# A change to a kernel

A Trainium2 kernel in Tile. Each change is traced through the code before it is run; then its result is given, and at the end why.

## The inputs

From the reference program:

~~~python
D_MODEL = 1024
BATCH = 1
SEQ = 512
DEPTH = 1
D_MIX = D_MODEL
D_RNN = D_MIX // 2
RNN_BLOCKS = 8
RNN_BW = D_RNN // RNN_BLOCKS
CONV_W = 4
RG_C = 8.0
D_ATT = D_MIX - D_RNN
HEAD_DIM = 64
N_HEADS = D_ATT // HEAD_DIM
Q_BLOCK = 128
D_FF = 2816
N_IN = 2 * D_RNN + 3 * D_ATT
EPS = 1e-6
kernel_name = "hybrid_rglru_stickbreaking_macaron"
_drawn_inputs = setup_inputs
def setup_inputs(seed: int = 0) -> dict:
    key = jax.random.key(seed)
    ks = jax.random.split(key, 24)
    f32 = jnp.float32
    def nrm(k, shape, scale):
        return jax.random.normal(k, shape, f32) * scale
    def gain(k, n):
        return 1.0 + 0.02 * jax.random.normal(k, (DEPTH, n), f32)
    a_base = jax.random.uniform(ks[13], (DEPTH, D_RNN), f32, 0.9, 0.999)
    s = a_base ** (1.0 / RG_C)
    rg_lambda = jnp.log(s) - jnp.log1p(-s)
    return {
        "x": nrm(ks[0], (BATCH, SEQ, D_MODEL), 1.0),
        "ffn1_norm": gain(ks[1], D_MODEL),
        "ffn1_w_gate": nrm(ks[2], (DEPTH, D_MODEL, D_FF), D_MODEL ** -0.5),
        "ffn1_w_up": nrm(ks[3], (DEPTH, D_MODEL, D_FF), D_MODEL ** -0.5),
        "ffn1_w_down": nrm(ks[4], (DEPTH, D_FF, D_MODEL), D_FF ** -0.5),
        "mix_norm": gain(ks[5], D_MODEL),
        "w_in": nrm(ks[6], (DEPTH, D_MODEL, N_IN), D_MODEL ** -0.5),
        "conv_w": nrm(ks[7], (DEPTH, CONV_W, D_RNN), CONV_W ** -0.5),
        "conv_b": nrm(ks[8], (DEPTH, D_RNN), 0.01),
        "rg_w_a": nrm(ks[9], (DEPTH, RNN_BLOCKS, RNN_BW, RNN_BW), RNN_BW ** -0.5),
        "rg_b_a": nrm(ks[10], (DEPTH, D_RNN), 0.01),
        "rg_w_x": nrm(ks[11], (DEPTH, RNN_BLOCKS, RNN_BW, RNN_BW), RNN_BW ** -0.5),
        "rg_b_x": nrm(ks[12], (DEPTH, D_RNN), 0.01),
        "rg_lambda": rg_lambda,
        "q_norm": gain(ks[14], HEAD_DIM),
        "k_norm": gain(ks[15], HEAD_DIM),
        "rnn_out_norm": gain(ks[16], D_RNN),
        "attn_out_norm": gain(ks[17], D_ATT),
        "w_out": nrm(ks[18], (DEPTH, D_MIX, D_MODEL), D_MIX ** -0.5),
        "ffn2_norm": gain(ks[19], D_MODEL),
        "ffn2_w_gate": nrm(ks[20], (DEPTH, D_MODEL, D_FF), D_MODEL ** -0.5),
        "ffn2_w_up": nrm(ks[21], (DEPTH, D_MODEL, D_FF), D_MODEL ** -0.5),
        "ffn2_w_down": nrm(ks[22], (DEPTH, D_FF, D_MODEL), D_FF ** -0.5),
    }
def setup_inputs(seed=0):
    import zlib
    import numpy as np
    out = dict(_drawn_inputs(seed))
    spreads = {}
    factors = {'ffn1_norm': 5.355,
     'mix_norm': 2.892,
     'rg_b_a': 64.0,
     'rg_b_x': 64.0,
     'q_norm': 8.0,
     'k_norm': 8.0,
     'rnn_out_norm': 133.124,
     'attn_out_norm': 137.052,
     'ffn2_norm': 30.559,
     'conv_b': 6.765}
    for name, (base, spread) in spreads.items():
        noise = np.random.default_rng([zlib.crc32(name.encode()), seed]).standard_normal(out[name].shape)
        drawn = base * np.exp(spread * noise) if base else spread * noise
        out[name] = __import__('jax').numpy.asarray(drawn.astype(out[name].dtype))
    for name, factor in factors.items():
        out[name] = (out[name] * factor).astype(out[name].dtype)
    return out
~~~

## The kernel

This version passes the check below. Parts that the changes do not touch are left out, as marked.

~~~python
from contextlib import ExitStack, nullcontext
import concourse.bass as bass
import concourse.tile as tile
from concourse import mybir
from concourse.masks import make_identity
from concourse._compat import with_exitstack
F32 = mybir.dt.float32
F32R = mybir.dt.float32r
BF16 = mybir.dt.bfloat16
AF = mybir.ActivationFunctionType
ALU = mybir.AluOpType
PSUM = bass.MemoryType.PSUM
P = 128
T = 512
D = 1024
KD = D // P
DFF = 2816
NF = DFF // P
DR = 512
NJ = DR // P
NB = T // P
HD = 64
NH = 8
EPS = 1e-6
RG_C = 8.0
PLAIN = 6
CHUNKS = [6, 6, 6, 4]
TH = T // 2
BETWEEN = (0, 2, 4, 6, 8, 10, 11, 12)
WARM = 9
STEPS = "ZFZFZWZFWZWFZWZPWZFWZWZPWZFWZWPWFCWFPCCSCR"
C_G1, C_GM, C_G2 = 0, 8, 16
C_CW, C_CB, C_BA, C_BX, C_LAM = 24, 40, 44, 48, 52
C_RN, C_AN, C_QN, C_KN = 56, 60, 64, 65
NVEC = 66
# ... lines 36 to 52 left out
):
    nc = tc.nc
    const = ctx.enter_context(tc.tile_pool(name="const", bufs=1))
    wpool = ctx.enter_context(tc.tile_pool(name="wpool", bufs=3))
    xpool = ctx.enter_context(tc.tile_pool(name="xpool", bufs=1))
    stat = ctx.enter_context(tc.tile_pool(name="stat", bufs=2))
    banks = {}
    def psum(name, **tags):
        if banks:
            banks.pop("stack").close()
        banks["stack"] = ExitStack()
        banks["pool"] = banks["stack"].enter_context(
            tc.tile_pool(name=f"ps_{name}", bufs=1, space=PSUM, reuse_waits="tile")
        )
        banks["tags"] = tags
    def f32(ap):
        return ap.bitcast(F32)
    def bank(name, tag="b"):
        return banks["pool"].tile([P, T], F32, tag=tag, name=name, bufs=banks["tags"][tag])
    mhalf = const.tile([P, 8], F32, tag="mhalf", name="mhalf")
    nc.vector.memset(mhalf, -0.5)
    vec = const.tile([P, NVEC], F32, tag="vec", name="vec")
    nc.scalar.dma_start(vec, vecs)
    warm = const.tile([P, 8], F32, tag="warm", name="warm")
    nc.scalar.activation(warm, mhalf, AF.Sigmoid)
    ones = const.tile([P, P], F32, tag="ones", name="ones")
    nc.vector.memset(ones, 1.0)
    ident = const.tile([P, P], F32, tag="ident", name="ident")
    make_identity(nc, ident)
    fut = const.tile([P, P], F32, tag="fut", name="fut")
# ... lines 83 to 87 left out
    for src, n in ((ident, "ident_b"), (fut, "fut_b")):
        t = const.tile([P, 2, P], BF16, tag=n, name=n)
        for half in range(2):
            for to in range(2):
                nc.vector.tensor_copy(t[to * HD : (to + 1) * HD, half, :], src[half * HD : (half + 1) * HD, :])
        halves_b.append(t)
    ident_b, fut_b = halves_b
    x = [xpool.tile([P, T], F32, tag=f"x{k}", name=f"x{k}") for k in range(KD)]
    def weights(src, name, n=KD * P, rows=1):
        raw = wpool.tile([P, n], F32, tag="wr", name=f"r_{name}")
        nc.sync.dma_start(raw if rows == 1 else raw.rearrange("p (k m) -> p k m", k=rows), src)
        return parts(raw, name, n)
    def parts(raw, name, n):
        hi = wpool.tile([P, n], F32R, tag="wh", name=f"h_{name}", bufs=4)
        nc.scalar.copy(hi, raw)
        lo = wpool.tile([P, n], F32R, tag="wl", name=f"l_{name}", bufs=4)
        nc.vector.tensor_sub(lo, raw, f32(hi))
        return hi, lo
    def weights_early(*args):
        with tc.high_priority(offset=200):
            return weights(*args)
    def mm3(out_, wh, wl, ah, al, start, stop):
        nc.tensor.matmul(out_, wh, ah, start=start, stop=False)
        nc.tensor.matmul(out_, wh, al, start=False, stop=False)
        return nc.tensor.matmul(out_, wl, ah, start=False, stop=stop)
    class Normed:
        def __init__(self, name):
            self.name = name
            self.h, self.l = {}, {}
            self.acc = None
        def add(self, xk, gain, j):
            n = self.name
            h = xpool.tile([P, T], F32R, tag="xh", name=f"xh_{n}{j}", bufs=8)
            high = nc.scalar.activation(h, xk, AF.Copy, scale=gain)
            l = xpool.tile([P, T], F32R, tag="xl", name=f"xl_{n}{j}", bufs=8)
            nc.vector.scalar_tensor_tensor(
                l, xk, gain, f32(h), op0=ALU.mult, op1=ALU.subtract
            )
            self.h[j], self.l[j] = h, l
            return high
        def square(self, xk, j, engine=None):
            n = self.name
            if self.acc is None:
                self.acc = stat.tile([P, T], F32, tag="sqa", name=f"sqa_{n}", bufs=1)
                nc.scalar.activation(self.acc, xk, AF.Square)
            else:
                sq = stat.tile([P, T], F32, tag="sq", name=f"sq_{n}{j}")
                nc.scalar.activation(sq, xk, AF.Square)
                (engine or nc.gpsimd).tensor_add(self.acc, self.acc, sq)
        def rsqrt(self, dim, tag="y"):
            n = self.name
            pt = self.pt = bank(f"pst_{n}", tag)
            for b in range(NB):
                self.summed = nc.tensor.matmul(
                    pt[:, b : b + 1],
                    self.acc[:, b * P : (b + 1) * P],
                    ones[:, 0:1],
                    start=True,
                    stop=True,
                )
            m = stat.tile([P, NB], F32, tag="m", name=f"m_{n}")
            nc.vector.tensor_scalar(
                m, pt[:, 0:NB], 1.0 / dim, EPS, op0=ALU.mult, op1=ALU.add
            )
            r = stat.tile([P, NB], F32, tag="r", name=f"r_{n}")
            nc.gpsimd.tensor_tensor(r, m, mhalf[:, 0:NB], op=ALU.pow)
            self.r = r
        def spread(self, same=False):
            n, r = self.name, self.r
            pt = self.pt if same else bank(f"psr_{n}", "y")
            for b in range(NB):
                self.spreading = nc.tensor.transpose(
                    pt[:, b * P : (b + 1) * P], r[:, b : b + 1].to_broadcast([P, P]), ident
                )
            rb = stat.tile([P, T], F32, tag="rb", name=f"rb_{n}", bufs=1)
            nc.scalar.copy(rb, pt)
            self.rb = rb
    B11, B21, B22, T1, T2, T3, T4 = range(7)
    def ffn(name, xn, wg, wu, wd, first, done):
        def products(f, between=None, tag="b"):
            n = f"{name}{f}"
            c = f % 2 * KD * P
            gh, gl = weights(wg[f // 2][:, c : c + KD * P], f"g{n}")
            uh, ul = weights(wu[f // 2][:, c : c + KD * P], f"u{n}")
            pg, pu = (bank(f"{p}{n}", tag) for p in ("pg", "pu"))
            each = ((pg, gh, gl), (pu, uh, ul))
            order = [(e, k) for e in each for k in range(KD)]
            if f == 0:
                order = [(e, k) for k in range(KD) for e in each]
            for i, ((pt, wh, wl), k) in enumerate(order):
                s = slice(k * P, (k + 1) * P)
                mm3(pt, wh[:, s], wl[:, s], xn.h[k], xn.l[k], k == 0, k == KD - 1)
                if between and i == KD - 1:
                    between()
            return pg, pu
        if first:
            ahead = first()
            ahead.append(products(len(ahead), tag="y"))
        else:
            ahead = [products(0), products(1)]
            xn.rsqrt(D)
            ahead.append(products(len(ahead), xn.spread, "y"))
        rb = xn.rb
        with tc.tile_pool(name=f"ffn_{name}", bufs=1, reuse_waits="tile") as fp:
            def flat(ap):
                return ap.rearrange("p c t -> p (c t)")
            def pair_tiles(p):
                n = f"{name}{p}"
                g = fp.tile([P, 4, TH], F32, tag="g", name=f"gg{n}", bufs=2)
                u = fp.tile([P, 4, TH], F32, tag="u", name=f"uu{n}")
                return g, u
            def split(u, p, i):
                n = f"{name}{p}"
                h = fp.tile([P, 2, T], F32R, tag=f"hh{i}", name=f"hh{n}")
                l = fp.tile([P, 2, T], F32R, tag=f"hl{i}", name=f"hl{n}")
                for t in range(2):
                    src = flat(u[:, 2 * t : 2 * t + 2, :])
                    nc.scalar.copy(h[:, t, :], src)
                    nc.vector.tensor_sub(l[:, t, :], src, f32(h[:, t, :]))
                return [(h[:, t, :], l[:, t, :]) for t in range(2)]
            def plain(p, i):
                g, u = pair_tiles(p)
                for t in range(2):
                    f = 2 * p + t
                    if f == len(ahead):
                        ahead.append(products(f))
                    gg, uu = flat(g[:, 2 * t : 2 * t + 2, :]), flat(u[:, 2 * t : 2 * t + 2, :])
                    pg, pu = ahead[f]
                    nc.vector.tensor_mul(gg, pg, rb)
                    nc.scalar.activation(gg, gg, AF.Silu)
                    nc.vector.tensor_mul(uu, pu, rb)
                    last = nc.vector.tensor_mul(uu, uu, gg)
                    if f < PLAIN - 2:
                        plain.last = last
                return split(u, p, i)
            held = {}
            def operands():
                extra = [6]
                def tiles(n):
                    if extra[0]:
                        extra[0] -= 1
                        i = extra[0]
                        return [fp.tile([P, 2, TH], F32R, tag=f"x{c}{i}", name=f"x{c}_{n}") for c in "hl"]
                    return [
                        xpool.tile([P, 2, TH], F32R, tag=f"x{c}", name=f"x{c}_{n}", bufs=8) for c in "hl"
                    ]
                for k in range(KD // 2):
                    n = f"s{name}{k}"
                    b = fp.tile([P, 8, TH], F32, tag="b", name=f"b{n}")
                    for kk, o in ((2 * k, b[:, 0:2, :][:, ::-1, :]), (2 * k + 1, b[:, 2:4, :])):
                        h, l = (f32(p[kk]).rearrange("p (c t) -> p c t", c=2) for p in (xn.h, xn.l))
                        nc.vector.tensor_add(o, h, l)
                        nc.vector.tensor_mul(o, o, rb.rearrange("p (c t) -> p c t", c=2))
                    nc.vector.tensor_sub(
                        b[:, 4:8:2, :], b[:, 1:4:2, :], b[:, 0:1, :].to_broadcast([P, 2, TH])
                    )
                    for o, t, m in ((5, 4, 3), (7, 5, 2)):
                        nc.vector.scalar_tensor_tensor(
                            b[:, o, :], b[:, t, :], -1.0, b[:, m, :], op0=ALU.mult, op1=ALU.subtract
                        )
                    for s in (B11, B22, T2, T4):
                        if s == T4 and k % 2:
                            h, l, o = *operands.last, 1
                        else:
                            h, l = tiles(f"{n}_{s}")
                            o = 0
                        w = 1 if s == T4 else 2
                        if w == 1:
                            operands.last = h, l
                        src = b[:, s + 1 : s + 1 + w, :]
                        nc.scalar.copy(h[:, o : o + w, :], src)
                        nc.vector.tensor_sub(l[:, o : o + w, :], src, f32(h[:, o : o + w, :]))
                        for i in range(w):
                            held[k, s + i] = h[:, o + i, :], l[:, o + i, :]
            def matrix(w, c, p):
                n = f"{c}{name}{p}"
                q = 4 * P
                raw = fp.tile([P, 4, q], F32, tag="raw", name=f"r{n}", bufs=3)
                nc.sync.dma_start(raw, w[p].rearrange("p (s w) -> p s w", s=4))
                sums = fp.tile([P, 3, q], F32, tag="sums", name=f"s{n}", bufs=2)
                with tc.issue_after(plain.last.ins):
                    nc.vector.tensor_add(sums[:, 1, :], raw[:, 2, :], raw[:, 0, :])
                s1 = raw[:, 0, :]
                nc.vector.tensor_add(s1, s1, raw[:, 1, :])
                nc.vector.tensor_add(sums[:, 0, :], raw[:, 2, :], s1)
                nc.vector.tensor_add(sums[:, 2, :], raw[:, 3, :], sums[:, 0, :])
                groups = [
                    [raw[:, 2:4, :]],
                    [sums[:, 0:1, :], raw[:, 0:1, :]],
                    [sums[:, 1:3, :]],
                    [raw[:, 1:2, :]],
                ]
                ws = []
                def get(group):
                    if group < len(ws):
                        return ws[group]
                    width = sum(a.shape[1] for a in groups[group]) * q
                    hi = wpool.tile([P, width], F32R, tag="wh", name=f"h_{n}{group}", bufs=4)
                    lo = wpool.tile([P, width], F32R, tag="wl", name=f"l_{n}{group}", bufs=4)
                    o = 0
                    for a in groups[group]:
                        a = flat(a)
                        to = slice(o, o + a.shape[1])
                        nc.scalar.copy(hi[:, to], a)
                        nc.vector.tensor_sub(lo[:, to], a, f32(hi[:, to]))
                        o += a.shape[1]
                    ws.append((hi, lo))
                    return hi, lo
                px, py = (bank(f"p{i}{n}", "b")[:, :TH] for i in "xy")
                def product(pt, group, half, b, start):
                    wh, wl = get(group)
                    for k in range(KD // 2):
                        s = slice((half * 4 + k) * P, (half * 4 + k + 1) * P)
                        bh, bl = held[k, b]
                        for i, (l, r) in enumerate(((wh, bh), (wh, bl), (wl, bh))):
                            nc.tensor.matmul(
                                pt, l[:, s], r, start=start and k == 0 and i == 0,
                                stop=k == KD // 2 - 1 and i == 2, skip_group_check=True,
                            )
                return [
                    (px, 0, 0, B11, True), (py, 0, 1, B21, True),
                    (px, 1, 0, T2, False), (py, 1, 1, T1, True),
                    (px, 2, 0, T3, False), (py, 2, 1, B22, False),
                    (px, 3, 0, T4, False),
                ], product
            def fast(p, i, between):
                g, u = pair_tiles(p)
                def keep(o, c):
                    def after(pt):
                        nc.scalar.copy(o[:, c, :], pt)
                    return after
                def add(o, c):
                    def after(pt):
                        nc.vector.tensor_add(o[:, c, :], pt, o[:, c, :])
                    return after
                def last_gate(pt):
                    nc.scalar.activation(g[:, 2, :], pt, AF.Silu, scale=-1.0)
                both = {}
                for c, w, o, end in (("g", wg, g, last_gate), ("u", wu, u, keep(u, 2))):
                    after = [keep(o, 0), add(o, 0), keep(o, 1), keep(o, 3), add(o, 3), add(o, 1), end]
                    steps, product = matrix(w, c, p)
                    both[c] = [(product, *z) for z in zip(steps, after)]
                between = iter(between)
                for z, c in enumerate("g0 g1 u0 u1 g2 g3 u2 u3 g4 g5 u4 g6 u5 u6".split()):
                    if z in BETWEEN:
                        next(between, lambda: None)()
                    product, step, after = both[c[0]][int(c[1])]
                    product(*step)
                    after(step[0])
                    if c == "g5":
                        nc.scalar.activation(flat(g[:, 0:2, :]), flat(g[:, 0:2, :]), AF.Silu)
                        nc.scalar.activation(g[:, 3, :], g[:, 3, :], AF.Silu, scale=-1.0)
                nc.vector.tensor_mul(u[:, 0:2, :], u[:, 0:2, :], g[:, 0:2, :])
                nc.vector.scalar_tensor_tensor(
                    u[:, 2:4, :], u[:, 2:4, :], -1.0, g[:, 2:4, :], op0=ALU.mult, op1=ALU.mult
                )
                return split(u, p, i)
            def down(f0, nf, hs):
                last = f0 + nf == NF
                two = None
                def block(k):
                    nonlocal two
                    n = f"{name}{f0}_{k}"
                    per = 2 if last else 1
                    if k % per == 0:
                        src = wd[k : k + per, :, f0 * P : (f0 + nf) * P].rearrange("k p m -> p k m")
                        two = weights(src, f"d{n}", per * nf * P, per)
                    wh, wl = (w[:, k % per * nf * P : (k % per + 1) * nf * P] for w in two)
                    cuts = (0, 3 * P, T) if last and done is None and k == KD - 1 else (0, T)
                    for t0, t1 in zip(cuts, cuts[1:]):
                        t = slice(t0, t1)
                        pt = bank(f"pd{n}_{t0}", "y")
                        for i in range(nf):
                            s = slice(i * P, (i + 1) * P)
                            mm3(pt[:, t], wh[:, s], wl[:, s], hs[i][0][:, t], hs[i][1][:, t], i == 0, i == nf - 1)
                        nc.vector.scalar_tensor_tensor(
                            x[k][:, t], pt[:, t], 0.5, x[k][:, t], op0=ALU.mult, op1=ALU.add
                        )
                        if last and done is None:
                            nc.sync.dma_start(out[:, k, t], x[k][:, t])
                    if last and done is not None:
                        done(k)
                return [lambda k=k: block(k) for k in range(KD)]
            f0, rest = 0, []
            for nf in CHUNKS:
                hs = []
                for i in range(nf // 2):
                    p = f0 // 2 + i
                    hs += plain(p, i) if 2 * p < PLAIN else fast(p, i, rest)
                    rest = []
                rest = down(f0, nf, hs)
                f0 += nf
                if f0 <= PLAIN or f0 == NF:
                    for step in rest:
                        step()
                    rest = []
                if f0 == PLAIN:
                    operands()
    psum("ffn_a", b=4, y=4)
    pt = bank("warm")
    for _ in range(WARM):
        nc.tensor.matmul(pt[:, :P], ones, ones, start=True, stop=True)
    n1 = Normed("a")
    def first_products():
        with tc.tile_pool(name="first", bufs=1, reuse_waits="tile") as fi:
            ws = [(w, f) for f in range(3) for w in (wg1, wu1)]
            raw, hi, lo, pts = [], [], [], []
            last = None
            for i in range(len(ws)):
                raw.append(fi.tile([P, KD * P], F32, tag=f"wr{i}", name=f"first_r{i}"))
                hi.append(fi.tile([P, KD * P], F32R, tag=f"wh{i}", name=f"first_h{i}"))
                lo.append(fi.tile([P, KD * P], F32R, tag=f"wl{i}", name=f"first_l{i}"))
                pts.append(bank(f"first_p{i}", "by"[i // 4]))
            for kk in range(KD // 2):
                s = slice(2 * kk * P, (2 * kk + 2) * P)
                nc.sync.dma_start(x[2 * kk], xT[:, 2 * kk, :])
                for i, (w, f) in enumerate(ws):
                    nc.sync.dma_start(raw[i][:, s], w[f // 2][:, f % 2 * KD * P :][:, s])
                nc.sync.dma_start(x[2 * kk + 1], xT[:, 2 * kk + 1, :])
            for kk in range(KD // 2):
                s = slice(2 * kk * P, (2 * kk + 2) * P)
                ks = (2 * kk, 2 * kk + 1)
                for k in ks:
                    n1.add(x[k], vec[:, C_G1 + k : C_G1 + k + 1], k)
                    if k == ks[0]:
                        for i in range(len(ws)):
                            if i == 0 or kk == 0 and i % 2 == 0:
                                nc.vector.tensor_copy(hi[i][:, s], raw[i][:, s])
                            else:
                                copied = nc.scalar.copy(hi[i][:, s], raw[i][:, s])
                                last = copied if kk == 1 else last
                        for i in range(len(ws)):
                            nc.vector.tensor_sub(lo[i][:, s], raw[i][:, s], f32(hi[i][:, s]))
                if kk == KD // 2 - 2:
                    with tc.issue_after(last.ins):
                        for k in range(KD):
                            n1.square(x[k], k, nc.vector)
                for k in ks:
# ... lines 426 to 428 left out
                    for wp, xp in ((hi, n1.h), (hi, n1.l), (lo, n1.h)):
                        if k == KD - 1 and wp is lo:
                            n1.spread()
                        for i in range(len(ws)):
                            nc.tensor.matmul(
                                pts[i],
                                wp[i][:, s],
                                xp[k],
                                start=k == 0 and wp is hi and xp is n1.h,
                                stop=k == KD - 1 and wp is lo,
                            )
        return [(pts[i], pts[i + 1]) for i in range(0, len(ws), 2)]
    nm = Normed("m")
    def into(norm, c, squares=True):
        def done(k):
            done.last = norm.add(x[k], vec[:, c + k : c + k + 1], k)
            if squares:
                norm.square(x[k], k)
        return done
# ... lines 448 to 450 left out
    mp = mix.enter_context(tc.tile_pool(name="mix", bufs=2, reuse_waits="tile"))
    lam = vec[:, C_LAM : C_LAM + NJ]
    sm = [mp.tile([P, NJ], F32, tag=f"lam{i}", name=f"lam{i}", bufs=1) for i in range(5)]
    nc.scalar.activation(sm[0], lam, AF.Abs)
    nc.scalar.activation(sm[0], sm[0], AF.Sigmoid, scale=-1.0)
    nc.vector.tensor_scalar(sm[1], sm[0], -1.0, 2.0, op0=ALU.mult, op1=ALU.add)
    nc.vector.reciprocal(sm[1], sm[1])
    nc.vector.tensor_mul(sm[1], sm[1], sm[0])
    nc.vector.tensor_mul(sm[2], sm[1], sm[1])
    nc.vector.tensor_scalar(sm[3], sm[2], 1.0 / 17, 1.0 / 15, op0=ALU.mult, op1=ALU.add)
    for d in (13, 11, 9, 7, 5, 3, 1):
        nc.vector.tensor_mul(sm[3], sm[3], sm[2])
        nc.vector.tensor_scalar_add(sm[3], sm[3], 1.0 / d)
    nc.vector.tensor_mul(sm[3], sm[3], sm[1])
    nc.vector.tensor_scalar(sm[4], lam, -1.0, 0.0, op0=ALU.mult, op1=ALU.max)
    nc.vector.scalar_tensor_tensor(sm[4], sm[3], 2.0, sm[4], op0=ALU.mult, op1=ALU.add)
    half_c = mp.tile([P, NJ], F32, tag="half_c", name="half_c", bufs=1)
    nc.vector.tensor_scalar_mul(half_c, sm[4], RG_C / 2)
    neg_c = mp.tile([P, NJ], F32, tag="neg_c", name="neg_c", bufs=1)
    nc.vector.tensor_scalar_mul(neg_c, sm[4], -RG_C)
    gq = mp.tile([P, 1], F32, tag="gq", name="gq", bufs=1)
    nc.vector.tensor_scalar_mul(gq, vec[:, C_QN : C_QN + 1], HD**-0.5)
    gk = vec[:, C_KN : C_KN + 1]
    def weights_gate():
        raw = wpool.tile([P, NJ * P], F32, tag="wr", name="gate_r")
        nc.sync.dma_start(raw, w_gate)
        hi = rp.tile([P, NJ * P], F32R, tag="gate_h", name="gate_h", bufs=1)
        nc.scalar.copy(hi, raw)
        lo = rp.tile([P, NJ * P], F32R, tag="gate_l", name="gate_l", bufs=1)
        nc.vector.tensor_sub(lo, raw, f32(hi))
        return hi, lo
    def v1(c):
        return vec[:, c : c + 1]
    rnn = ExitStack()
    rp = rnn.enter_context(tc.tile_pool(name="rnn", bufs=1, reuse_waits="tile"))
    tau = rp.tile([P, NJ, T], F32, tag="tau", name="tau")
    dec = rp.tile([P, NJ, T], F32, tag="dec", name="dec")
    ix, gel, conv, box = [], [], [], {}
    def project(j, between=None):
        ws = [weights_early(w_rg[c], f"{n}{j}") for c, n in ((j, "xr"), (NJ + j, "ga"))]
        pts = [bank(f"p{n}{j}", "y" if (j, n) == (0, "ga") else "b") for n in ("xr", "ga")]
        order = [(i, k) for i in range(2) for k in range(KD)]
        if j == 0:
            order = [(i, k) for k in range(KD) for i in range(2)]
        for i, k in order:
            s = slice(k * P, (k + 1) * P)
            (wh, wl), ks = ws[i], [kk for ii, kk in order if ii == i]
            mm3(pts[i], wh[:, s], wl[:, s], nm.h[k], nm.l[k], k == ks[0], k == ks[-1])
            if between and (i, k) == order[KD - 1]:
                between()
        return pts
    def convolve(j, pr, pg):
        xr = rp.tile([P, T + 3], F32, tag="xr", name=f"xr{j}")
        nc.vector.memset(xr[:, 0:3], 0.0)
        nc.vector.tensor_mul(xr[:, 3:], pr, nm.rb)
        g = rp.tile([P, T], F32, tag=f"gel{j}", name=f"gel{j}")
        nc.vector.tensor_mul(g, pg, nm.rb)
        xc = rp.tile([P, T], F32, tag="xc", name=f"xc{j}", bufs=2)
        nc.gpsimd.tensor_scalar(
            xc, xr[:, 3:], v1(C_CW + 3 * NJ + j), v1(C_CB + j), op0=ALU.mult, op1=ALU.add
        )
        for w in range(3):
            nc.vector.scalar_tensor_tensor(
                xc, xr[:, w : w + T], v1(C_CW + w * NJ + j), xc, op0=ALU.mult, op1=ALU.add
            )
        xch = rp.tile([P, T], F32R, tag="xch", name=f"xch{j}", bufs=2)
        nc.scalar.copy(xch, xc)
        xcl = rp.tile([P, T], F32R, tag="xcl", name=f"xcl{j}", bufs=2)
        nc.vector.tensor_sub(xcl, xc, f32(xch))
        conv.append((xc, xch, xcl))
        g2 = rp.tile([P, T], F32, tag="g2", name=f"g2{j}")
        nc.scalar.activation(g2, g, AF.Square)
        k0 = 2.0 * (2.0 / 3.141592653589793) ** 0.5
        engine = nc.vector if j == NJ - 1 else nc.gpsimd
        engine.tensor_scalar(g2, g2, k0 * 0.044715, k0, op0=ALU.mult, op1=ALU.add)
        engine.tensor_mul(g2, g2, g)
        box["gelu"] = nc.scalar.activation(g2, g2, AF.Sigmoid)
        nc.gpsimd.tensor_mul(g, g, g2)
        gel.append(g)
    def gate(j, after=None):
        xc, xch, xcl = conv[j]
        s = slice(j * P, (j + 1) * P)
        pts = [bank(f"pa{j}_{half}", "y") for half in range(2)]
        halves = [slice(half * HD, (half + 1) * HD) for half in range(2)]
        with tc.issue_after(after.ins) if after else nullcontext():
            for n, (w, y) in enumerate(((gate_h, xch), (gate_h, xcl), (gate_l, xch))):
                for pt, rows in zip(pts, halves):
                    box["gated"] = nc.tensor.matmul(pt, w[rows, s], y[rows, :], start=n == 0, stop=n == 2)
        i = rp.tile([P, T], F32, tag=f"ix{j}", name=f"ix{j}")
        for pt, own, other in zip(pts, halves, halves[::-1]):
# ... lines 541 to 544 left out
        with tc.issue_after(box["gelu"].ins):
            box["tanh"] = nc.scalar.activation(tau[:, j, :], dec[:, j, :], AF.Tanh, scale=half_c[:, j : j + 1])
        nc.gpsimd.tensor_mul(i, i, xc)
        ix.append(i)
    yrh, yrl = [], []
    yn = Normed("r")
    def recur():
        with tc.issue_after(box["tanh"].ins):
            for j in range(NJ):
                last = nc.scalar.activation(dec[:, j, :], dec[:, j, :], AF.Exp, scale=neg_c[:, j : j + 1])
        with tc.issue_after(last.ins):
            for j in range(NJ):
# ... lines 557 to 559 left out
        for j in range(NJ):
            nc.vector.tensor_mul(ix[j], ix[j], tau[:, j, :])
            nc.vector.scalar_tensor_tensor(
                ix[j], dec[:, j, :], 1.0, ix[j], op0=ALU.add, op1=ALU.mult
            )
            nc.vector.tensor_tensor_scan(
                tau[:, j, :], dec[:, j, :], ix[j], 0.0, op0=ALU.mult, op1=ALU.add
            )
            nc.vector.tensor_mul(gel[j], gel[j], tau[:, j, :])
            yn.square(gel[j], j, nc.vector)
    def rnn_out():
        yn.spread(same=True)
        for j in range(NJ):
            nc.vector.tensor_mul(gel[j], gel[j], yn.rb)
            h = xpool.tile([P, T], F32R, tag="xh", name=f"yrh{j}", bufs=8)
            nc.scalar.activation(h, gel[j], AF.Copy, scale=v1(C_RN + j))
            l = xpool.tile([P, T], F32R, tag="xl", name=f"yrl{j}", bufs=8)
            nc.vector.scalar_tensor_tensor(
                l, gel[j], v1(C_RN + j), f32(h), op0=ALU.mult, op1=ALU.subtract
            )
            yrh.append(h)
            yrl.append(l)
    def weights_out(k, c, n):
        src = w_out[k : k + n, :, c * DR : (c + 1) * DR].rearrange("k p m -> p k m")
        wh, wl = weights_early(src, f"o{c}_{k}", n * DR, n)
        return [[p[:, i * DR : (i + 1) * DR] for p in (wh, wl)] for i in range(n)]
    qkT = {}
    for n in "qk":
        for p in "hl":
            qkT[n + p] = mp.tile([P, NJ, T], F32R, tag=f"{n}T{p}", name=f"{n}T{p}", bufs=1)
    v = []
    def project_qkv(c, n, between):
        pts = [bank(f"p{n}{b}", "y" if n == "v" and b > 1 else "b") for b in range(NB)]
        done, after = 0, None
        for kk in range(KD // 2):
            wh, wl = (weights if n == "v" and kk == 0 else weights_early)(w_qkv[c, kk], f"{n}{kk}")
            ks = (2 * kk, 2 * kk + 1)
            order = [(k, b) for k in ks for b in range(NB)]
            if kk == KD // 2 - 1 or n == "v" and kk == 0:
                order = [(k, b) for b in range(NB) for k in ks]
            for k, b in order:
                t = slice(b * P, (b + 1) * P)
                s = slice((k % 2) * DR, (k % 2 + 1) * DR)
                with tc.issue_after(after.ins) if after else nullcontext():
                    last = mm3(pts[b], nm.h[k][:, t], nm.l[k][:, t], wh[:, s], wl[:, s], k == 0, k == KD - 1)
                done += 1
                if done in between:
                    after = between[done](last) or after
        return pts
    def heads(ap):
        return ap.rearrange("p (h d) -> p h d", h=NH)
    def norm_heads(n, pts):
        nats = []
        for b in range(NB):
            rb = nm.r[:, b : b + 1]
            sq = rp.tile([P, DR], F32, tag="nsq", name=f"nsq{n}{b}", bufs=1)
            nc.scalar.activation(sq, pts[b], AF.Square, scale=rb)
            m = stat.tile([P, NH], F32, tag="m8", name=f"m8{n}{b}")
            nc.vector.tensor_reduce(m, heads(sq), axis=mybir.AxisListType.X, op=ALU.add)
            nc.vector.tensor_scalar(m, m, 1.0 / HD, EPS, op0=ALU.mult, op1=ALU.add)
            r = stat.tile([P, NH], F32, tag="r8", name=f"r8{n}{b}")
            nc.gpsimd.tensor_tensor(r, m, mhalf, op=ALU.pow)
            tag, bufs = ("nat", 3) if n == "q" else (("xch", "xcl")[b % 2], 2)
            nat = rp.tile([P, DR], F32, tag=tag, name=f"nat{n}{b}", bufs=bufs)
            nc.vector.scalar_tensor_tensor(
# ... lines 625 to 632 left out
        return nats
    def turn(n, nats, blocks=range(NB), after=None):
        for b in blocks:
            nat = nats[b]
            pt = bank(f"pt{n}{b}")
            with tc.issue_after(after.ins) if after else nullcontext():
                for j in range(NJ):
                    s = slice(j * P, (j + 1) * P)
                    last = nc.tensor.transpose(pt[:, s], nat[:, s], ident)
            gain = gq if n == "q" else gk
            dh = qkT[n + "h"][:, :, b * P : (b + 1) * P]
            dl = qkT[n + "l"][:, :, b * P : (b + 1) * P]
            src = pt.rearrange("p (j t) -> p j t", j=NJ)
            nc.scalar.activation(dh, src, AF.Copy, scale=gain)
            nc.vector.scalar_tensor_tensor(
                dl, src, gain, f32(dh), op0=ALU.mult, op1=ALU.subtract
            )
        return last
# ... lines 651 to 663 left out
    def gate_and_recur(last):
        gate(3, last)
        recur()
        return box["gated"]
# ... lines 668 to 681 left out
    for b in range(NB):
        rb = nm.r[:, b : b + 1]
        v.append(mp.tile([P, DR], F32, tag=f"v{b}", name=f"v{b}", bufs=1))
        nc.scalar.activation(v[b], pv[b], AF.Copy, scale=rb)
    rnn.close()
    psum("att", z=4, w=2, o=1, y=1)
    def weigh_out(pt, ws, yh, yl, js):
        wh, wl = ws
        for j in js:
            s = slice(j * P, (j + 1) * P)
            last = mm3(pt, wh[:, s], wl[:, s], yh[j], yl[j], j == 0, j == NJ - 1)
        return last
    W = 3 * P
    with tc.tile_pool(name="att", bufs=2, reuse_waits="tile") as ap:
# ... lines 696 to 698 left out
        for qbs in ((3,), (2,), (1, 0)):
            w = sum(qb + 1 for qb in qbs) * P
            m = ap.tile([P, 2 * w], F32, tag=f"m{qbs[0]}", name=f"marks{qbs[0]}", bufs=1)
# ... lines 702 to 709 left out
        last = []
        def step():
            return tc.issue_after(last[-1].ins) if last else nullcontext()
        def weigh(qbs, pair):
            pzs = [bank(f"pz{qbs[0]}_{h}", "z") for h in pair]
# ... lines 715 to 744 left out
            s = ap.tile([P, 2, col], F32, tag="s", name=f"s{u}")
            be = ap.tile([P, 2, col], F32, tag="be", name=f"be{u}", bufs=3)
            rest = ap.tile([P, 2, col], F32, tag="rest", name=f"rest{u}", bufs=1)
# ... lines 748 to 764 left out
        def turn_weights(qbs, be, ws):
            nb = sum(qb + 1 for qb in qbs)
            pws = [bank(f"pw{qbs[0]}_{i}", "w") for i in range(2)]
            for i, (pw, wt) in enumerate(zip(pws, ws)):
# ... lines 769 to 775 left out
                for qb in qbs:
# ... lines 777 to 782 left out
                    c += n
        def attend(pair, py, ws):
            for b in range(NB):
                with step():
                    for i, h in enumerate(pair):
                        both = nc.tensor.matmul(
                            py[i * HD : (i + 1) * HD, b * P :],
                            v[b][:, h * HD : (h + 1) * HD],
                            ws[i][:, b * W + b * P : b * W + T],
                            start=b == 0,
                            stop=b == NB - 1,
                        )
                last.append(both)
        def take(j, py):
            gain = v1(C_AN + j)
            h = xpool.tile([P, T], F32R, tag="xh", name=f"yah{j}", bufs=8)
            nc.scalar.activation(h, py, AF.Copy, scale=gain)
            l = xpool.tile([P, T], F32R, tag="xl", name=f"yal{j}", bufs=8)
            na.square(py, j, nc.vector)
            nc.vector.scalar_tensor_tensor(l, py, gain, f32(h), op0=ALU.mult, op1=ALU.subtract)
            yah.append(h)
            yal.append(l)
# ... lines 805 to 808 left out
        def next_weights(c):
            if not pending[c]:
                pending[c].extend(weights_out((len(out_r), len(begun))[c], c, 2))
            return pending[c].pop(0)
        def begin(tag):
            w = next_weights(1)
            pt = bank(f"po1_{len(begun)}", tag)
            with step():
                last.append(weigh_out(pt, w, yah, yal, range(NJ - 1)))
            begun.append((pt, w))
        for what in STEPS:
            if what == "Z":
                scored.append(weigh(*units[len(scored)]))
            elif what == "W":
                qbs, pair = units[turned]
                if pair not in ws:
                    ws[pair] = [ap.tile([P, 4 * W + P], F32, tag="wt", name=f"wt{h}", bufs=4) for h in pair]
                turn_weights(qbs, scored[turned], ws[pair])
                turned += 1
            elif what == "F":
# ... lines 829 to 834 left out
                out_r.append(ap.tile([P, T], F32, tag="yo", name=f"yr{k}", bufs=2))
# ... lines 836 to 854 left out
        for k in range(KD):
# ... lines 856 to 860 left out
            tmp = ap.tile([P, T], F32, tag="yo", name=f"yo{k}", bufs=2)
# ... lines 862 to 871 left out
_INS = [
    "xT", "vecs", "wg1", "wu1", "wd1", "w_rg", "w_qkv", "w_gate", "w_out", "wg2", "wu2", "wd2",
]
def _layout(x, ffn1_norm, ffn1_w_gate, ffn1_w_up, ffn1_w_down, mix_norm, w_in,
# ... lines 876 to 879 left out
    def cols(v):
        return np.asarray(v).reshape(-1, P).T
    def by_block(w):
        k, n = w.shape
        return w.reshape(k // P, P, n // P, P).transpose(2, 1, 0, 3).reshape(n // P, P, k)
    def by_pairs(w):
        o = by_block(w).reshape(NF, P, KD, P)
        o = np.concatenate([o[:, :, 0::2], o[:, :, 1::2]], axis=2).reshape(NF, P, KD * P)
        o = np.concatenate([o[1::2], o[0::2]], axis=2)
        b = by_block(w)
        o[: PLAIN // 2] = np.concatenate([b[0:PLAIN:2], b[1:PLAIN:2]], axis=2)
        return o
    w = np.asarray(w_in)[0]
    qkv = w[:, 2 * DR :].reshape(KD // 2, 2, P, 3, DR).transpose(3, 0, 2, 1, 4)
    def gates(a, x):
        a, x = np.asarray(a)[0], np.asarray(x)[0]
        o = np.empty((P, NJ, P), a.dtype)
        for n in range(2 * NJ):
            r = (n % 2) * HD
            o[r : r + HD, n // 2, r : r + HD] = a[n]
            o[r : r + HD, n // 2, HD - r : 2 * HD - r] = x[n]
        return o.reshape(P, NJ * P)
    def swapped(v):
        return np.asarray(v).reshape(-1, 2, HD)[:, ::-1].reshape(-1)
    vecs = np.concatenate(
        [
# ... lines 906 to 908 left out
            cols(np.tile(np.asarray(q_norm[0]), 2)), cols(np.tile(np.asarray(k_norm[0]), 2)),
# ... lines 910 to 927 left out
def kernel(**inputs):
# ... lines 929 to 934 left out
    for name in _INS:
        a = laid[name]
        arrays[f"in_{name}"] = a
        args.append(nc.dram_tensor(f"in_{name}", a.shape, mybir.dt.from_np(a.dtype), kind="ExternalInput").ap())
    args.append(nc.dram_tensor("out_yT", (P, KD, T), F32, kind="ExternalOutput").ap())
# ... lines 940 to 945 left out
~~~

## The check

Each version is built for the chip and then run in the instruction-level simulator with its race detector on. The run must end, and the outputs must be finite and agree with the reference within bounds. A version can fail by a data race, a semaphore race, a deadlock, NaN or inf, wrong values, a read of memory that it has not written, or a refusal by the build. The simulator fills memory that was never written with NaN and refuses most reads of bytes that still belong to an earlier tile. Tile gives a tile its slot at its first write; tiles of one tag take their slots in the order in which the code first writes them, while other ready work may be reordered; a deadlock over slots is found when the kernel is built.

## Change 1, to the kernel above

~~~diff
--- before.py
+++ after.py
@@ -193,17 +193,18 @@
                 return ap.rearrange("p c t -> p (c t)")
             def pair_tiles(p):
                 n = f"{name}{p}"
-                g = fp.tile([P, 4, TH], F32, tag="g", name=f"gg{n}", bufs=2)
-                u = fp.tile([P, 4, TH], F32, tag="u", name=f"uu{n}")
-                return g, u
+                g = fp.tile([P, 4, TH], F32, tag="g", name=f"gg{n}")
+                u = fp.tile([P, 4, 2, TH], F32, tag="o", name=f"uu{n}", bufs=2)
+                return g, u.rearrange("p a b t -> p (a b) t")[:, :4, :]
             def split(u, p, i):
                 n = f"{name}{p}"
                 h = fp.tile([P, 2, T], F32R, tag=f"hh{i}", name=f"hh{n}")
                 l = fp.tile([P, 2, T], F32R, tag=f"hl{i}", name=f"hl{n}")
                 for t in range(2):
-                    src = flat(u[:, 2 * t : 2 * t + 2, :])
-                    nc.scalar.copy(h[:, t, :], src)
-                    nc.vector.tensor_sub(l[:, t, :], src, f32(h[:, t, :]))
+                    src = u[:, 2 * t : 2 * t + 2, :]
+                    ht, lt = (o[:, t, :].rearrange("p (c t) -> p c t", c=2) for o in (h, l))
+                    nc.scalar.copy(ht, src)
+                    nc.vector.tensor_sub(lt, src, f32(ht))
                 return [(h[:, t, :], l[:, t, :]) for t in range(2)]
             def plain(p, i):
                 g, u = pair_tiles(p)
@@ -226,14 +227,14 @@
                 def tiles(n):
                     if extra[0]:
                         extra[0] -= 1
-                        i = extra[0]
-                        return [fp.tile([P, 2, TH], F32R, tag=f"x{c}{i}", name=f"x{c}_{n}") for c in "hl"]
+                        both = fp.tile([P, 2, 2, TH], F32R, tag=f"xb{extra[0]}", name=f"xb_{n}")
+                        return [both[:, 0], both[:, 1]], both
                     return [
                         xpool.tile([P, 2, TH], F32R, tag=f"x{c}", name=f"x{c}_{n}", bufs=8) for c in "hl"
-                    ]
+                    ], None
                 for k in range(KD // 2):
                     n = f"s{name}{k}"
-                    b = fp.tile([P, 8, TH], F32, tag="b", name=f"b{n}")
+                    b = fp.tile([P, 8, TH], F32, tag="raw", name=f"b{n}", bufs=3)
                     for kk, o in ((2 * k, b[:, 0:2, :][:, ::-1, :]), (2 * k + 1, b[:, 2:4, :])):
                         h, l = (f32(p[kk]).rearrange("p (c t) -> p c t", c=2) for p in (xn.h, xn.l))
                         nc.vector.tensor_add(o, h, l)
@@ -246,19 +247,23 @@
                             b[:, o, :], b[:, t, :], -1.0, b[:, m, :], op0=ALU.mult, op1=ALU.subtract
                         )
                     for s in (B11, B22, T2, T4):
+                        w = 1 if s == T4 else 2
                         if s == T4 and k % 2:
-                            h, l, o = *operands.last, 1
+                            to, both = operands.last, None
                         else:
-                            h, l = tiles(f"{n}_{s}")
-                            o = 0
-                        w = 1 if s == T4 else 2
-                        if w == 1:
-                            operands.last = h, l
+                            to, both = tiles(f"{n}_{s}")
                         src = b[:, s + 1 : s + 1 + w, :]
-                        nc.scalar.copy(h[:, o : o + w, :], src)
-                        nc.vector.tensor_sub(l[:, o : o + w, :], src, f32(h[:, o : o + w, :]))
+                        if both is None or w == 1:
+                            moves = [(to[i], src[:, i, :]) for i in range(w)]
+                            moves = [(o[:, 0, :], o[:, 1, :], z) for o, z in moves]
+                        else:
+                            moves = [(both[:, :, 0, :], both[:, :, 1, :], src)]
+                        for h, l, z in moves:
+                            nc.scalar.copy(h, z)
+                            nc.vector.tensor_sub(l, z, f32(h))
                         for i in range(w):
-                            held[k, s + i] = h[:, o + i, :], l[:, o + i, :]
+                            held[k, s + i] = to[i]
+                        operands.last = to[1:]
             def matrix(w, c, p):
                 n = f"{c}{name}{p}"
                 q = 4 * P
@@ -293,16 +298,16 @@
                         o += a.shape[1]
                     ws.append((hi, lo))
                     return hi, lo
-                px, py = (bank(f"p{i}{n}", "b")[:, :TH] for i in "xy")
+                px, py = (bank(f"p{i}{n}", "b") for i in "xy")
                 def product(pt, group, half, b, start):
                     wh, wl = get(group)
                     for k in range(KD // 2):
                         s = slice((half * 4 + k) * P, (half * 4 + k + 1) * P)
-                        bh, bl = held[k, b]
-                        for i, (l, r) in enumerate(((wh, bh), (wh, bl), (wl, bh))):
+                        for i, (l, r) in enumerate(((wh, held[k, b]), (wl, held[k, b][:, 0, :]))):
+                            r = r if i else flat(r)
                             nc.tensor.matmul(
-                                pt, l[:, s], r, start=start and k == 0 and i == 0,
-                                stop=k == KD // 2 - 1 and i == 2, skip_group_check=True,
+                                pt[:, : r.shape[1]], l[:, s], r, start=start and k == 0 and i == 0,
+                                stop=k == KD // 2 - 1 and i == 1, skip_group_check=True,
                             )
                 return [
                     (px, 0, 0, B11, True), (py, 0, 1, B21, True),
@@ -311,20 +316,21 @@
                     (px, 3, 0, T4, False),
                 ], product
             def fast(p, i, between):
-                g, u = pair_tiles(p)
+                n = f"{name}{p}"
+                og, ou = (fp.tile([P, 4, 2, TH], F32, tag="o", name=f"o{c}{n}", bufs=2) for c in "gu")
+                g = fp.tile([P, 4, TH], F32, tag="g", name=f"gg{n}")
+                u = ou[:, :, 0, :]
                 def keep(o, c):
                     def after(pt):
-                        nc.scalar.copy(o[:, c, :], pt)
+                        nc.scalar.copy(flat(o[:, c]), pt)
                     return after
                 def add(o, c):
                     def after(pt):
-                        nc.vector.tensor_add(o[:, c, :], pt, o[:, c, :])
+                        nc.vector.tensor_add(flat(o[:, c]), pt, flat(o[:, c]))
                     return after
-                def last_gate(pt):
-                    nc.scalar.activation(g[:, 2, :], pt, AF.Silu, scale=-1.0)
                 both = {}
-                for c, w, o, end in (("g", wg, g, last_gate), ("u", wu, u, keep(u, 2))):
-                    after = [keep(o, 0), add(o, 0), keep(o, 1), keep(o, 3), add(o, 3), add(o, 1), end]
+                for c, w, o in (("g", wg, og), ("u", wu, ou)):
+                    after = [keep(o, 0), add(o, 0), keep(o, 1), keep(o, 3), add(o, 3), add(o, 1), keep(o, 2)]
                     steps, product = matrix(w, c, p)
                     both[c] = [(product, *z) for z in zip(steps, after)]
                 between = iter(between)
@@ -334,9 +340,12 @@
                     product, step, after = both[c[0]][int(c[1])]
                     product(*step)
                     after(step[0])
-                    if c == "g5":
-                        nc.scalar.activation(flat(g[:, 0:2, :]), flat(g[:, 0:2, :]), AF.Silu)
-                        nc.scalar.activation(g[:, 3, :], g[:, 3, :], AF.Silu, scale=-1.0)
+                    if c == "g6":
+                        nc.vector.tensor_add(g, og[:, :, 0, :], og[:, :, 1, :])
+                        for i, sign in ((0, 1.0), (2, -1.0)):
+                            half = flat(g[:, i : i + 2, :])
+                            nc.scalar.activation(half, half, AF.Silu, scale=sign)
+                nc.vector.tensor_add(u, u, ou[:, :, 1, :])
                 nc.vector.tensor_mul(u[:, 0:2, :], u[:, 0:2, :], g[:, 0:2, :])
                 nc.vector.scalar_tensor_tensor(
                     u[:, 2:4, :], u[:, 2:4, :], -1.0, g[:, 2:4, :], op0=ALU.mult, op1=ALU.mult
~~~

### Trace

**1. The hunks in order.**
- `pair_tiles`: tag "g" drops from two buffers to one. `u` becomes the first half of a `[P, 4, 2, TH]` tile, tag "o", two buffers.
- `split`: source and targets become `[P, 2, TH]` views.
- `operands.tiles`: one `[P, 2, 2, TH]` tile `xb{i}` replaces an `xh{i}`/`xl{i}` pair. The xpool pair stays. `b` moves to tag "raw".
- `operands` loop: each held entry becomes one `[P, 2, TH]` piece (high, low). `operands.last` is assigned differently.
- `product`: one 512-column matmul covers `wh` against high and low; a 256-column matmul covers `wl` against high. `px` and `py` are whole banks.
- `fast`: `og` and `ou` keep 512 columns per quadrant. `g` is summed at "g6" and `u` after the loop. Silu moves to "g6".

**2. Space.** Per partition, the old tags cost g 2 × 4096 + u 4096 + b 8192 = 20480 bytes. The new ones cost g 4096 + o 2 × 8192 = 20480. The extras were 12 × 2048 = 24576 and are now 6 × 4096 = 24576. `b` is 8 × 256 × 4 = 8192 bytes, as is a `raw` tile of 4 × 512 × 4. The total does not change.

**3. The plain pairs.** `u.rearrange("p a b t -> p (a b) t")[:, :4, :]` is the first 1024 contiguous floats. `flat(u[:, 2*t : 2*t+2, :])` is therefore a contiguous 512 columns that `tensor_mul(uu, pu, rb)` writes before `split` reads. In `split`, `ht` views `h[:, t, :]` as 2 × 256, the shape of `src`. Data order is kept, both for contiguous `u` and for `ou[:, :, 0, :]`.

**4. PSUM in `product`.** Does the narrower second matmul leave columns uncleared? At k = 0, i = 0 of a start step, the start flag clears the bits of the whole 2 KiB bank, and `flat(r)` is 2 × 256 = 512 columns, so every column is written. At i = 1, `r.shape[1]` is 256, so `wl` times high adds into columns 0:256. Columns 256:512 receive only `wh` times low. The PSUM page of the Trainium skill says that a matmul without the first flag adds where the bit is set. Step (px, 1, T2, False) thus adds over all 512 columns. 512 fp32 fit one bank. Two banks for each of g and u use exactly the four of `b=4`.

**5. Evacuation.** `keep(o, 0)` copies 512 columns from `pt` into `flat(o[:, 0])`. `add` has one PSUM input and one SBUF input, and VectorE may take one from PSUM. The order for g is keep 0, add 0, keep 1, keep 3, add 3, add 1, keep 2, so at "g6" all four quadrants of `og` are written. `tensor_add(g, og[:, :, 0, :], og[:, :, 1, :])` then sums the halves. The signs are 1.0 for quadrants 0 and 1, -1.0 for 2 and 3, as in the removed lines. After "u6", `tensor_add(u, u, ou[:, :, 1, :])` does the same for u. This arithmetic holds.

**6. Slots of "o" and "raw".** For a fast pair, `og` is first written at g0 and `ou` at u0; `og` is last read at "g6", `ou` in `split`. The next pair's two tiles follow those uses in program order. The four `b` tiles come before every `raw` tile of `matrix`, and each is used up inside its own k. No cycle appears.

**7. Operand tiles, k = 0.** The extras run 5, 4, 3, 2 for B11, B22, T2 and T4. For s = B11, w = 2, `moves` is one entry `(both[:, :, 0, :], both[:, :, 1, :], src)`, so `to[0]` holds B11 high and low and `to[1]` holds B21. For T4, w = 1, only `to[0]` is written, and `operands.last = to[1:]` leaves the spare piece for k = 1. This is sound so far.

**8. k = 1. Is the spare piece still in `operands.last` at T4?** The removed code assigned it only under `if w == 1`. The new line `operands.last = to[1:]` stands at the level of `for i in range(w):`, inside `for s in (B11, B22, T2, T4)`, so it runs for every s.
- s = B11 takes `xb1`; last becomes the piece holding B21.
- s = B22 takes `xb0`; last becomes the piece holding T1.
- s = T2 takes an xpool pair, so `both` is None and `moves` has two entries. `to[0]` receives T2 and `to[1]` receives T3. `held[1, T3] = to[1]`, and last becomes `[to[1]]`.
- s = T4 with k % 2 true runs `to, both = operands.last, None`. `to[0]` is the T3 piece. The copy and `tensor_sub` write T4 high and low over it, and `held[1, T4] = to[0]` names the same bytes.

**9. Do T3 and T4 differ?** In `b`, slot 1 is B11, slot 0 B12, slot 2 B21, slot 3 B22. Slot 6 is B22 − B12, which is T3. Slot 5 is −(B11 − B12) − B22, and slot 7 is −slot 5 − B21 = B11 + B22 − B12 − B21, which is T4. They differ by B11 − B21, activations of full size in different channel blocks.

**10. Does anything read T3 before the overwrite?** `held` is read only in `product`, reached through `fast`, which runs for pairs at or beyond `PLAIN`. `operands()` is called when `f0 == PLAIN`, so all its writes precede those reads in program order, and Tile orders the reads after the last write. Step (px, 2, 0, T3, False) therefore multiplies by T4 at k = 1.

**11. k = 2 and k = 3.** At k = 2, all four steps take xpool pairs; T4 writes `to[0]`, and the spare `to[1]` is never written or read. At k = 3, T2 again leaves its T3 piece as last, and T4 overwrites it. Two of the four k terms of every T3 product are wrong, for g and u, in all eight fast pairs, in both FFN calls. A tile that is declared and never written takes no slot by the stated rule, so the k = 2 spare blocks nothing; no read of it exists.

**12. Does another failure come first?** The overwritten piece is initialised, finite and ordered by Tile, so no NaN, race or unwritten read follows from it. The xpool tiles at k = 1 reuse the slots of `xn.h[0]` and `xn.l[0]`, read in k = 0; the k = 2 ones reach slot 4, read when k = 2 builds `b`. Unseen lines in `first_products` do not bear on this.

**13. Weighing.** The overwrite of T3 by T4 is certain on every schedule. It enters quadrants 3 and 2 through `px`, giving errors of the order of the result itself, far beyond rounding. Space, banks, slots and shapes close. The forecast is a run that ends with finite outputs that disagree with the reference.

Verdict before the run: it gives wrong values (chance of passing: 3 in 100).

### Result

The version deadlocked.

~~~text
DeadlockException: Deadlock detected!
Tile hha4_1368 (needed by I-1370, InstTensorCopy from kernel.py::206) is waiting for a slot of tag 'hh2' of pool 'ffn_a' (bufs=1); all of that tag's slots are held by hha3_1173.
Tile rua7_1984 (needed by I-1985, InstDMACopy from kernel.py::271) is waiting for a slot of tag 'raw' of pool 'ffn_a' (bufs=3); all of that tag's slots are held by rga6_1572, rga7_1975, rua6_1581.
Tile sga7_1977 (needed by I-1978, InstTensorTensor from kernel.py::274) is waiting for a slot of tag 'sums' of pool 'ffn_a' (bufs=2); all of that tag's slots are held by sga6_1574, sua6_1583.
Tile oga6_1569 (needed by I-1628, InstTensorCopy from kernel.py::325) is waiting for a slot of tag 'o' of pool 'ffn_a' (bufs=2); all of that tag's slots are held by oua4_1180, oua5_1375.
Tile r_da6_6_1873 (needed by I-1874, InstDMACopy from kernel.py::98) is waiting for a slot of tag 'wr' of pool 'wpool' (bufs=3); all of that tag's slots are held by r_da6_3_1736, r_da6_4_1786, r_da6_5_1834.
Tile h_da6_3_1738 (needed by I-1739, InstTensorCopy from kernel.py::102) is waiting for a slot of tag 'wh' of pool 'wpool' (bufs=4); all of that tag's slots are held by h_da6_0_1592, h_da6_1_1640, h_da6_2_1688, h_ga61_1712.
If the tiles on a line above must be live at the same time, raise bufs= for their tag or give some of them another tag.
  line 949, in kernel: with tile.TileContext(nc, schedule_with_timeline_sim=True) as tc:
~~~

## Trying a fix

The message puts hha4 in tag 'hh2', held by hha3, although CHUNKS gives pairs 3 and 4 i = 0 and 1. The new loop `for i, sign in ((0, 1.0), (2, -1.0)):` in `fast` reuses the parameter `i` and leaves it at 2, so `split(u, p, i)` sends every fast pair to hh2 and hl2. hha3 is free only after all down blocks of chunk 6 have read it, and each also reads pair 4, whose first write waits for that slot. Meanwhile oua4 cannot leave tag 'o', so oga6 waits; down's weights fill 'wr' and 'wh', and 'raw' and 'sums' stall behind them. The loop needs its own variable; more buffers would leave the wrong tag. Separately, step 8's overwrite is real: `operands.last` must change only when w is 1.

~~~diff
--- before.py
+++ after.py
@@ -264,5 +264,6 @@
                         for i in range(w):
                             held[k, s + i] = to[i]
-                        operands.last = to[1:]
+                        if w == 1:
+                            operands.last = to[1:]
             def matrix(w, c, p):
                 n = f"{c}{name}{p}"
@@ -343,6 +344,6 @@
                     if c == "g6":
                         nc.vector.tensor_add(g, og[:, :, 0, :], og[:, :, 1, :])
-                        for i, sign in ((0, 1.0), (2, -1.0)):
-                            half = flat(g[:, i : i + 2, :])
+                        for q, sign in ((0, 1.0), (2, -1.0)):
+                            half = flat(g[:, q : q + 2, :])
                             nc.scalar.activation(half, half, AF.Silu, scale=sign)
                 nc.vector.tensor_add(u, u, ou[:, :, 1, :])
~~~

Pairs 3, 4 and 5 get hh0, hh1 and hh2 again, and the eight down blocks run inside pair 6 before its split. T4 at odd k now fills the spare piece kept from the even k. The xpool count is 14 - 6 = 8 pairs, equal to bufs=8, and the last low-tag tile is first written at k = 3, after all eight normed pairs are read. Space is unchanged. The risk left is a slot cycle on 'o' or 'raw' that the first one hid. Chance of passing: 88 in 100.

The patched version passed the check.

The run confirms that the patched version builds, ends and agrees with the reference; it was not run on a chip. The rename cures the fault for the check, adds no order and gives up no part of the change. No run tested either hunk alone. "down's weights fill 'wr' and 'wh'" is false for 'wh': one of its four slots is held by h_ga61_1712, a gate weight of pair 6.

## Why change 1 failed

The rule that decides the case is Python's, seen in the code: a `for` loop rebinds a name of the enclosing function, parameters included, and the last value stays. Before the change no line of the body of `fast` rebound the parameter `i`, so `return split(u, p, i)` passed on the caller's index, and the tags differed within a chunk.

The second fault, step 8's, rests on a rule seen in the code too: a piece put aside for a later k must keep its name until then, and before the change `if w == 1:` protected it.

On a chip. The build stops while the instructions are being ordered, so no program exists and nothing reaches a chip.

The trace in hindsight. Step 5 checked the signs of `for i, sign in ((0, 1.0), (2, -1.0))` but not the name it binds. Step 6 concluded "No cycle appears" after looking only at "o" and "raw"; that conclusion is false, and no step visited the tags `hh{i}` and `hl{i}`, where the cycle lies. The signature `def fast(p, i, between)` and the unchanged return line after the loop would have shown 2 for pair 3, pair 4 and pair 5.

Step 12 asked whether another failure comes first and, of the slots, considered only those of `xpool`; step 13 said that slots close, which is false. The overwrite of T3 by T4 in step 8 holds as read from the code: a second fault of the failing version, whose values were never run because the build stopped. The patched version does not have it.

To carry over. When a change adds a loop inside a function, check whether its variable rebinds a parameter or a local name that a later line uses, here to form a tile tag. Then recount which tiles share that one-buffer tag while later matmuls still need them all.
